# A change to a kernel

A Trainium2 kernel in raw Bass. Each change is traced through the code before it is run; then its result is given, and at the end why.

## The inputs

From the reference program:

~~~python
D_MODEL = 1024
BATCH = 1
SEQ = 1024
DEPTH = 1
DEC_BATCH = 8
DEC_SEQ = 4
PAST_LEN = 1024
PAGE_SIZE = 128
A_HEAD_DIM = 64
A_WIDTH = D_MODEL // 2
A_HEADS = A_WIDTH // A_HEAD_DIM
A_GROUPS = 2
A_HPG = A_HEADS // A_GROUPS
A_STATE = 64
A_CONV = 4
A_CONV_DIM = A_WIDTH + 2 * A_GROUPS * A_STATE
A_CHUNK = 128
B_CH = 16
B_WIDTH = D_MODEL // 2
B_GROUPS = B_WIDTH // B_CH
B_STATE = 64
C_HEAD_DIM = 64
C_WIDTH = D_MODEL // 2
C_HEADS = C_WIDTH // C_HEAD_DIM
C_KV_HEADS = 2
C_GQA = C_HEADS // C_KV_HEADS
C_KV_WIDTH = C_KV_HEADS * C_HEAD_DIM
WINDOW = 128
REL_BUCKETS = 32
REL_MAX_DIST = 128
D_FF = -(-8 * D_MODEL // (3 * 256)) * 256
N_BRANCH = 3
EPS = 1e-6
OFF_Z = 0
OFF_XBC = OFF_Z + A_WIDTH
OFF_DT = OFF_XBC + A_CONV_DIM
OFF_U = OFF_DT + A_HEADS
OFF_Q = OFF_U + B_WIDTH
OFF_K = OFF_Q + C_WIDTH
OFF_V = OFF_K + C_KV_WIDTH
OFF_GATE = OFF_V + C_KV_WIDTH
IN_COLS = OFF_GATE + N_BRANCH * D_MODEL
kernel_name = 'hybrid_ssd_s5_swa_step'
~~~

The reference program's inputs, by name, type and shape:

~~~text
x_prompt: float32 [1, 1024, 1024]
x_sample: float32 [8, 4, 1024]
state_ssd: float32 [1, 8, 8, 64, 64]
state_conv: float32 [1, 8, 3, 768]
state_s5_re: float32 [1, 8, 32, 64]
state_s5_im: float32 [1, 8, 32, 64]
cache_k: float32 [1, 8, 128, 2, 64]
cache_v: float32 [1, 8, 128, 2, 64]
norm1_w: float32 [1, 1024]
w_in: float32 [1, 1024, 5640]
conv_w: float32 [1, 4, 768]
conv_b: float32 [1, 768]
ssd_a_log: float32 [1, 8]
ssd_dt_bias: float32 [1, 8]
ssd_d: float32 [1, 8]
ssd_norm_w: float32 [1, 512]
s5_lam_re: float32 [1, 32, 64]
s5_lam_im: float32 [1, 32, 64]
s5_log_dt: float32 [1, 32]
s5_b_re: float32 [1, 32, 64, 16]
s5_b_im: float32 [1, 32, 64, 16]
s5_c_re: float32 [1, 32, 16, 64]
s5_c_im: float32 [1, 32, 16, 64]
s5_d: float32 [1, 32, 16]
s5_w_glu: float32 [1, 512, 1024]
attn_sinks: float32 [1, 8]
w_br_a: float32 [1, 512, 1024]
w_br_b: float32 [1, 512, 1024]
w_br_c: float32 [1, 512, 1024]
w_out: float32 [1, 1024, 1024]
norm2_w: float32 [1, 1024]
w_ffn_up: float32 [1, 1024, 5632]
w_ffn_down: float32 [1, 2816, 1024]
rel_bias: float32 [32, 8]
final_norm_w: float32 [1024]
~~~

## The kernel

This version passes the check below. Parts that the changes do not touch are left out, as marked.

~~~python
from contextlib import ExitStack
import math
import numpy as np
import concourse.bass as bass
from concourse import mybir
F32 = mybir.dt.float32
F32R = mybir.dt.float32r
BF16 = mybir.dt.bfloat16
ACT = mybir.ActivationFunctionType
ALU = mybir.AluOpType
AX = mybir.AxisListType
P = 128
D = 1024
SEQ = 1024
NSEQ, DSEQ = 8, 4
SMP = NSEQ * DSEQ
T = SEQ + SMP
KD = D // P
NBLK = SEQ // P
SUB = 8
CH = SEQ // SUB
CB = P // SUB
# ... lines 23 to 26 left out
CHUNKS = [(0, 384), (384, 384), (768, T - 768)]
NEG = -1e30
NBUCKET = 32
# ... lines 30 to 34 left out
UNIT0, TILE0, TILE_END = {}, {}, []
_u = _m = 0
for _name, _n, _per in STAGES:
    UNIT0[_name], TILE0[_name] = _u, _m
    for _ in range(_n):
        _m += _per
        _u += 1
        TILE_END.append(_m)
# ... lines 43 to 51 stand in the diff
    nf = np.maximum(n, 1).astype(np.float32)
    large = exact + (np.log(nf / np.float32(exact)) / np.float32(math.log(128 / exact))
                     * np.float32(NBUCKET - exact)).astype(np.int32)
    return np.where(n < exact, n, np.minimum(large, NBUCKET - 1))
PCOL = {}
def _fields():
    at = 0
# ... lines 59 to 66 left out
NPAR = _fields()
def shape_constants():
# ... lines 69 to 76 left out
    c["ones"] = np.ones((P, P))
    c["mask"] = np.where(c["tri"] > 0, 0.0, NEG)
    tri_s = ((bs[:, None] == bs[None, :]) & (ts[:, None] <= ts[None, :])).astype(np.float64)
# ... lines 80 to 94 stand in the diff
    hot[NBUCKET] = np.where(ok, 0.0, NEG)
    return c, hot
def build(nc, io):
    NG = 32
    NP = NG // 2
    UC = CH + 1 + 2 * NSEQ
    YC = CH + 1 + NSEQ
    top = ExitStack()
    ps_all = top.enter_context(nc.psum_tensor("ps", [P, 8, 512], F32))
    acc = [ps_all[:, n, :] for n in range(3)]
    bank = [ps_all[:, n, :] for n in range(8)]
    def sb(stack, name, shape, dt=F32):
        return stack.enter_context(nc.sbuf_tensor(name, shape, dt))
    def sem(name):
        return top.enter_context(nc.semaphore(name))
    HH = sb(top, "HH", [P, KD, T], F32R)
    HL = sb(top, "HL", [P, KD, T], F32R)
    WRAW = sb(top, "WRAW", [P, 2, 1024])
    WH = sb(top, "WH", [P, 2, 1024], F32R)
    WL = sb(top, "WL", [P, 2, 1024], F32R)
    GT = sb(top, "GT", [P, T])
    PRM = sb(top, "PRM", [P, NPAR])
    IDB = sb(top, "IDB", [P, P], BF16)
    MASKB = sb(top, "MASKB", [P, P], BF16)
    MASKSB = sb(top, "MASKSB", [SMP, SMP], BF16)
    ZERO = sb(top, "ZERO", [P, 1])
    RC = sb(top, "RC", [P, NBLK + 1])
    def prm(name, a=0, n=None):
        at, width = PCOL[name]
        return PRM[:, at + a:at + (width if n is None else a + n)]
    IDENT = prm("ident")
    ps5 = ExitStack()
# ... lines 127 to 145 stand in the diff
    OFF_re = sb(p1, "OFF_re", [P, NP, P])
    OFF_im = sb(p1, "OFF_im", [P, NP, P])
    STT = sb(p1, "STT", [P, 2, NP, P])
    KT = sb(p1, "KT", [P, NG, SUB, 16])
    U = sb(p1, "U", [P, NG, UC])
# ... lines 151 to 161 left out
    p1 = ExitStack()
    KTS = sb(p1, "KTS", [P, SUB, NG, 16])
    p1.close()
    p1 = ExitStack()
# ... lines 166 to 171 left out
    PU = sb(p2, "PU", [P, 8, T])
    PX = sb(p2, "PX", [P, 12, T])
    pc = ExitStack()
    pdt = ExitStack()
    DTT = sb(pdt, "DTT", [P, 10, 9, 8])
# ... lines 177 to 189 left out
    L = sb(pd, "L", [P, 8, P])
# ... lines 191 to 213 left out
    MT = PX[:, 10, 0:2 * 384].rearrange("p (a c) -> p a c", a=2)
# ... lines 215 to 234 left out
    def dma_sem(name):
        return sem("dma_" + name)
# ... lines 237 to 239 left out
    bsscr = nc.dram_tensor("bias_s_scratch", (8, BW_S), F32, kind="Internal").ap()
    N_OUT_TOTAL = 11 + 3 * KD
    LF = L[0:SMP, :, :].rearrange("p a b -> p (a b)")
    LS = LF[:, 0:512].rearrange("p (i h q) -> p i h q", i=2, h=8)
# ... lines 244 to 250 left out
    def softplus_and_cumsum(dve, do, sync, tt, ts, stt):
# ... lines 252 to 281 left out
        do(stt(f(5), f(5), 2.0, f(1), ALU.mult, ALU.add))
        sync()
# ... lines 284 to 289 stand in the diff
    acc_done = [sem(f"acc_done{n}") for n in range(3)]
    acc_free = [sem(f"acc_free{n}") for n in range(3)]
    sq_done, sq_used = sem("square_done"), sem("square_added")
# ... lines 293 to 298 stand in the diff
    kt_zero, tap_mm, tap_ev, s_kt = sem("kt_zeroed"), sem("taps_done"), sem("taps_evicted"), dma_sem("kt_shifted")
    stt_mm, stt_ev = sem("stt_transposed"), sem("stt_evicted")
# ... lines 301 to 319 left out
    s_bias = [dma_sem(f"bias_loaded{i}") for i in range(2)]
# ... lines 321 to 323 left out
    tp_mm, pt_ok, pv_mm, yc_ok = sem("probs_transposed"), sem("pt_ready"), sem("pv_done"), sem("y_c_ready")
    s_ks, ks_ok, s_vc, vn_mm, vn_ok = (dma_sem("k_cache"), sem("k_all_ready"), dma_sem("v_cache"),
# ... lines 326 to 332 stand in the diff
    rc_ok, rs_all = sem("rstd_by_token"), sem("rstd_spread")
    chain, row_tile = sem("dve_chain"), sem("row_tile_done")
    cn_sq, cn_add, cn_sum = sem("late_square_done"), sem("late_square_added"), sem("chunk_sum_done")
    cn_root, cn_rc, cn_rs = sem("chunk_root_done"), sem("chunk_rstd"), sem("chunk_rstd_spread")
# ... lines 337 to 343 stand in the diff
    def as_steps(a, n0, nb):
        return a[:, 0:SEQ].rearrange("p (s n c) -> p n s c", s=SUB, c=CB)[:, n0:n0 + nb]
    def as_blocks(a, nb):
# ... lines 347 to 354 stand in the diff
        def wait(eng, k):
            for n in range(3):
# ... lines 357 to 364 stand in the diff
             weight="norm2", stage="out"),
# ... lines 366 to 372 stand in the diff
        m = NORMS[q]
        for k in range(m["tiles"]):
            g = SQ_BASE[q] + k
            m["source_ready"](nc.scalar, k)
            if k >= 2:
                nc.scalar.wait_ge(sq_used, g - 1)
            nc.scalar.activation(m["sq"][k % 2][:], m["src"](k), ACT.Square).then_inc(sq_done, 1)
            if beside is not None:
# ... lines 381 to 392 stand in the diff
        g = SQ_BASE[q] + k
        dve.wait_ge(sq_done, g + 1)
        if k == 0:
            dve.tensor_copy(m["acc"][:], m["sq"][0][:]).then_inc(sq_used, 1)
        else:
            dve.wait_ge(sq_used, g)
            dve.tensor_tensor(m["acc"][:], m["acc"][:], m["sq"][k % 2][:], ALU.add).then_inc(sq_used, 1)
    def norm_sum_dve(q, first=0):
# ... lines 401 to 409 stand in the diff
        return bank[7 - n % 2][:, 496 + 4 * n:500 + 4 * n]
    def chunk_spread_at(n):
        return bank[6 + n % 2]
    def chunk_squares_act(q, n):
        m = NORMS[q]
        c0, w = CHUNKS[n]
        t0 = TILE0[m["stage"]]
        for k in LATE:
            nc.scalar.wait_ge(acc_free[n], t0 + k + 1)
# ... lines 419 to 421 left out
    def chunk_root_act(q, n):
        nc.scalar.wait_ge(cn_sum, 3 * (q - 2) + n + 1)
        parts = [(P, 3 * n, 3 * n + 3)] if n < 2 else [(P, 6, 8), (SMP, 8, 9)]
        for rows, a, b in parts:
            nc.scalar.activation(RC[0:rows, a:b], chunk_sums_at(n)[0:rows, a - 3 * n:b - 3 * n], ACT.Sqrt,
                                 bias=prm("eps")[0:rows], scale=1.0 / D).then_inc(cn_root, 1)
    def chunk_add_dve(q, n):
        m, dve = NORMS[q], nc.vector
        c0, w = CHUNKS[n]
# ... lines 431 to 442 left out
            dve.tensor_tensor(m["acc"][:, c0:c0 + w], m["acc"][:, c0:c0 + w], m["sq"][k % 2][:, c0:c0 + w],
                              ALU.add).then_inc(cn_add, 1)
    def chunk_recip_dve(q, n):
        dve = nc.vector
        dve.wait_ge(cn_root, 4 * (q - 2) + (n + 1 if n < 2 else 4))
        parts = [(P, 3 * n, 3 * n + 3)] if n < 2 else [(P, 6, 8), (SMP, 8, 9)]
        for rows, a, b in parts:
# ... lines 450 to 454 left out
            last = nc.tensor.matmul(chunk_sums_at(n)[0:w, j - 3 * n:j - 3 * n + 1], NORMS[q]["acc"][:, P * j:P * j + w],
                                    prm("ones", 0, 1), start=True, stop=True)
        last.then_inc(cn_sum, 1)
    def chunk_spread_pe(q, n):
# ... lines 459 to 465 left out
        last.then_inc(cn_rs, 1)
    def norm_sum_pe(q):
        m = NORMS[q]
        nc.tensor.wait_ge(sq_used, SQ_BASE[q] + m["tiles"])
        for j in range(NBLK + 1):
            w = P if j < NBLK else SMP
# ... lines 472 to 478 stand in the diff
                                    IDENT[0:w, 0:w], start=True, stop=True)
            if j % 3 == 2:
                last.then_inc(rs_all, 1)
    def pool_low(q, i):
        return q == 2 and i % 3 == 1
    def low_wait(eng, q, i):
        by_pool = sum(pool_low(q, x) for x in range(i + 1))
        eng.wait_ge(h_lo, HF_BASE[q] + i + 1 - by_pool)
        if by_pool:
            eng.wait_ge(h_lo_pool, by_pool)
    def norm_low_dve(q, i):
# ... lines 490 to 493 left out
        c0, w = CHUNKS[n]
        dve.wait_ge(h_hi, b + i + 1)
        dve.tensor_tensor(HL[:, k, c0:c0 + w], m["hf"][i % len(m["hf"])][:, 0:w], HH[:, k, c0:c0 + w].bitcast(F32),
                          ALU.subtract).then_inc(h_lo, 1)
    def norm_split_dve(q, i0=0, i1=3 * KD):
        m, dve = NORMS[q], nc.vector
        slots = len(m["hf"])
# ... lines 501 to 512 stand in the diff
                                     root, ALU.mult, ALU.mult).then_inc(hf_done, 1)
            if i >= 1:
                norm_low_dve(q, i - 1)
        if i1 == 3 * KD:
            norm_low_dve(q, i1 - 1)
    def norm_split_act(q, beside=None, i0=0, i1=3 * KD):
        m, b = NORMS[q], HF_BASE[q]
        for i in range(i0, i1):
            n, k = divmod(i, KD)
            c0, w = CHUNKS[n]
            nc.scalar.wait_ge(hf_done, b + i + 1)
            nc.scalar.copy(HH[:, k, c0:c0 + w], m["hf"][i % len(m["hf"])][:, 0:w]).then_inc(h_hi, 1)
            if beside is not None:
                beside(i)
    def y_dst(j):
        return PX[:, j, :] if j < 4 else PU[:, j - 4, :]
    ATTN_STEPS = [*range(NBLK), None, *range(NBLK, 2 * NBLK)]
    NSTEP = len(ATTN_STEPS)
# ... lines 531 to 558 stand in the diff
        sp.dma_start(WRAW[:, 0, :], io["w"][UNITS - 1]).then_inc(s_raw[0], 16)
        for n, (c0, w) in enumerate(CHUNKS):
            for k in range(0, KD, 2):
                sp.wait_ge(y_ok, KD * n + k + 1)
                sp.dma_start(io["y"][k][:, c0:c0 + w], X1[:, k, c0:c0 + w]).then_inc(s_out, 16)
        sp.wait_ge(s_out, 16 * N_OUT_TOTAL)
# ... lines 565 to 575 stand in the diff
                pool.wait_ge(acc_done[2], tiles_done)
            nc.gpsimd.tensor_tensor(WH[:, slot, :], WRAW[:, slot, :], bc(ZERO[:, 0:1], [P, 1024]),
                                    ALU.add).then_inc(w_hi, 1)
            pool.wait_ge(w_hi, lows_before + 1)
            nc.gpsimd.tensor_tensor(WL[:, slot, :], WRAW[:, slot, :], WH[:, slot, :].bitcast(F32),
                                    ALU.subtract).then_inc(split_ok, 1)
        def norm_lows():
            for i in range(3 * KD):
                if pool_low(2, i):
                    n, k = divmod(i, KD)
                    c0, w = CHUNKS[n]
                    pool.wait_ge(h_hi, HF_BASE[2] + i + 1)
                    nc.gpsimd.tensor_tensor(HL[:, k, c0:c0 + w], HF5[i % 6][:, 0:w], HH[:, k, c0:c0 + w].bitcast(F32),
                                            ALU.subtract).then_inc(h_lo_pool, 1)
# ... lines 590 to 603 stand in the diff
                split_apart(u)
                u += 1
# ... lines 606 to 613 stand in the diff
            pairs = (e - u) // 2
# ... lines 615 to 624 left out
    def _(pe):
        def mm3(out, k, slot, rh, rl, start, stop, apart=None):
            if apart is None:
                wh, wl = WH[:, slot, k * P:(k + 1) * P], WL[:, slot, k * P:(k + 1) * P]
            else:
                wh, wl = (a[:, k * P:(k + 1) * P] for a in high_low(apart))
            nc.tensor.matmul(out, wh, rl, start=start, stop=False)
            nc.tensor.matmul(out, wl, rh, start=False, stop=False)
            return nc.tensor.matmul(out, wh, rh, start=False, stop=stop)
# ... lines 634 to 642 left out
        def tile(no, slot, koff, nk, RH, RL, kbase=0, before=None, chunks=range(3), before_no=None):
# ... lines 644 to 653 left out
        def unit(u, slot, tiles):
            pe.wait_ge(split_ok, u + 1)
            for args, kw in tiles:
                tile(args[0], slot, *args[1:], **kw)
        def gate(g, chunks=range(3)):
            u = (UNIT0["gates1"] + g) if g < 12 else (UNIT0["gates2"] + g - 12)
            no = (TILE0["gates1"] + g) if g < 12 else (TILE0["gates2"] + g - 12)
            unit(u, u % 2, [((no, 0, KD, HH, HL), dict(chunks=chunks))])
# ... lines 662 to 666 left out
        def first_unit(name, before, pairs=4, nk=KD, RH=HH, RL=HL):
# ... lines 668 to 683 left out
        def first_pair(name, before):
            u, no = UNIT0[name], TILE0[name]
            pe.wait_ge(split_ok, u + 2)
            for n, (c0, w) in enumerate(CHUNKS):
                if no > 0:
                    pe.wait_ge(acc_free[n], no)
                for k in range(KD):
                    before(n, k)
                    for s in range(2):
                        last = mm3(acc_of(no + s, n)[:, 0:w], k, (u + s) % 2, HH[:, k, c0:c0 + w], HL[:, k, c0:c0 + w],
                                   k == 0, k == KD - 1, apart=u + s)
                        if k == KD - 1:
                            last.then_inc(acc_done[n], 1)
                    if (n, k) == (0, 4):
# ... lines 698 to 724 stand in the diff
            wt = (W_re, W_im)[i // 4]
# ... lines 726 to 732 stand in the diff
        pe.wait_ge(tap_ev, 1)
        for pr in range(NP):
# ... lines 735 to 891 left out
        def scores(p):
# ... lines 893 to 909 left out
            for i in range(4):
                at = (i % 2) * 256
# ... lines 912 to 918 left out
        gate(21, [1, 2])
# ... lines 920 to 926 stand in the diff
        for n in range(NBLK):
            nc.tensor.transpose(bank[6 + n // 4][:, (n % 4) * P:(n % 4 + 1) * P], blk(PX[:, 7, :], n), IDENT)
# ... lines 929 to 960 left out
        def pv(p):
# ... lines 962 to 965 left out
            if a is None:
                pe.wait_ge(s_vc, 16)
                for b in range(NSEQ):
                    for kv in range(2):
                        at = (2 * (b // 4) + kv) * P + 32 * (b % 4)
# ... lines 971 to 1013 left out
    def _(act):
# ... lines 1015 to 1020 left out
        def evict(no, dst):
            for n, (c0, w) in enumerate(CHUNKS):
                act.wait_ge(acc_done[n], no + 1)
                nc.scalar.copy(dst[:, c0:c0 + w], acc[n][:, 0:w]).then_inc(acc_free[n], 1)
        def evicted(no):
            for n in range(3):
                act.wait_ge(acc_free[n], no + 1)
        def gate(g):
            no = (TILE0["gates1"] + g) if g < 12 else (TILE0["gates2"] + g - 12)
            if g >= 1:
# ... lines 1031 to 1039 stand in the diff
        nc.scalar.activation(SF("mag"), SF("ar"), ACT.Exp).then_inc(mag_ok, 1)
# ... lines 1041 to 1079 stand in the diff
                           bank[5 + i % 2][:]).then_inc(stt_ev, 1)
        act.wait_ge(tap_mm, 1)
        act.wait_ge(kt_zero, 1)
        nc.scalar.copy(KTS[:, SUB - 1, :, :].rearrange("p g h -> p (g h)"), bank[7][:]).then_inc(tap_ev, 1)
# ... lines 1084 to 1090 stand in the diff
                pr = 4 * b + j
                act.wait_ge(y_ev, pr + 1)
# ... lines 1093 to 1129 left out
        for i, dst in enumerate(dests):
# ... lines 1131 to 1149 left out
        for n in range(NBLK + 1):
            smp = n == NBLK
            rows = SMP if smp else P
# ... lines 1153 to 1170 left out
            for h in range(8):
                dst = LS[:, 0, h, :] if smp else L[:, h, :]
                last = nc.scalar.activation(dst, bank[5 + h // 4][0:rows, (h % 4) * rows:(h % 4 + 1) * rows], ACT.Exp,
                                            bias=DTT[0:rows, 7, n, h:h + 1])
# ... lines 1175 to 1182 left out
        act.wait_ge(h_ok, NBLK + 1 + NSEQ)
# ... lines 1184 to 1188 left out
        outs_landed()
        act.wait_ge(yn_ok, 4)
# ... lines 1191 to 1198 stand in the diff
        def exps(p):
            act.wait_ge(sm_ok, p + 1)
# ... lines 1201 to 1214 left out
        def y_high(q):
            for j in range(4):
                src = [PU[:, j, :], PX[:, j, :], PU[:, 4 + j, :]][q]
# ... lines 1218 to 1285 left out
        for n, (c0, w) in enumerate(CHUNKS):
# ... lines 1287 to 1289 left out
        norm_squares_act(2, beside=lambda k: x_again(6 + k) if k < 2 else None)
# ... lines 1291 to 1294 left out
        norm_split_act(2, i1=3)
        chunk_squares_act(2, 2)
        norm_split_act(2, i0=3, i1=8)
        chunk_root_act(2, 2)
        norm_split_act(2, i0=8)
# ... lines 1300 to 1321 left out
        for n, (c0, w) in enumerate(CHUNKS):
# ... lines 1323 to 1327 left out
    def _(dve):
# ... lines 1329 to 1373 left out
        ts(SF("r"), SF("r"), PI, ALU.min, -PI, ALU.max).then_inc(red_pre, 1)
# ... lines 1375 to 1382 stand in the diff
        do(nc.vector.memset(PWA[:, 0, :, 0], 1.0))
        def unit(re, im):
            do(tt(t4[0], re, re))
            do(tt(t4[1], im, im))
            sync()
            do(tt(t4[0], t4[0], t4[1], ALU.add))
            sync()
            do(ts(t4[0], t4[0], -0.5, ALU.mult, 1.5, ALU.add))
            sync()
            do(tt(re, re, t4[0]))
            do(tt(im, im, t4[0]))
            sync()
# ... lines 1395 to 1422 left out
        do(tt(SF("f_re"), t4[0], SF("den")))
# ... lines 1424 to 1430 stand in the diff
        do(ts(BC[:, 3, :, :], BC[:, 3, :, :], -1.0, ALU.mult))
# ... lines 1432 to 1444 left out
        def combine(dst, a, x, b, y, op):
# ... lines 1446 to 1448 left out
            do(tt(v4(dst[:]), v4(dst[:]), tmp, op))
            sync()
# ... lines 1451 to 1459 stand in the diff
        sq(SF("q_re"), SF("q_im"), SF("cos"), SF("sin"))
        sq(SF("q2_re"), SF("q2_im"), SF("q_re"), SF("q_im"))
        sq(SF("up_re0"), SF("up_im0"), SF("q2_re"), SF("q2_im"))
        for lv in range(6):
            sq(SF(f"up_re{lv + 1}"), SF(f"up_im{lv + 1}"), SF(f"up_re{lv}"), SF(f"up_im{lv}"))
# ... lines 1465 to 1470 stand in the diff
        s3 = [P, NP, NSEQ]
# ... lines 1472 to 1667 left out
        for half in range(2):
            if half == 1:
                dve.wait_ge(ss_mm, NBLK + 4)
            else:
                dve.wait_ge(bt_ok, NBLK + 1)
            tt(BTM, bc(BT[0:SMP, :].unsqueeze(1), [SMP, 4, P]),
               bc(prm("seqmask", 4 * half, 4)[0:SMP, :].unsqueeze(2), [SMP, 4, P])).then_inc(btm_ok, 1)
            for b in range(4 * half, 4 * half + 4):
# ... lines 1676 to 1678 left out
                dve.wait_ge(ss_mm, NBLK + b + 1)
# ... lines 1680 to 1686 stand in the diff
        def maxima(p):
# ... lines 1688 to 1790 left out
        for n, (c0, w) in enumerate(CHUNKS):
# ... lines 1792 to 1905 left out
        at, n = PCOL[name]
# ... lines 1907 to 1941 left out
    ks = a["cache_k"][0].reshape(NSEQ, P, P).transpose(2, 0, 1)
# ... lines 1943 to 1949 left out
    io, arrays = {}, {}
    for name, v in ins.items():
        arrays["in_" + name] = _np.ascontiguousarray(v, dtype=f32)
        io[name] = nc.dram_tensor("in_" + name, v.shape, F32, kind="ExternalInput").ap()
    for name, shape in outs.items():
        io[name] = nc.dram_tensor("out_" + name, shape, F32, kind="ExternalOutput").ap()
# ... lines 1956 to 1974 left out
~~~

## The check

Each version is built for the chip and then run in the instruction-level simulator with its race detector on. The run must end, and the outputs must be finite and agree with the reference within bounds. A version can fail by a data race, a semaphore race, a deadlock, NaN or inf, wrong values, a read of memory that it has not written, or a refusal by the build. The simulator fills memory that was never written with NaN and refuses most reads of bytes that still belong to an earlier tile.

## Change 1, to the kernel above

~~~diff
--- before.py
+++ after.py
@@ -43,9 +43,9 @@
 UNITS = _u
 BW_P = CB * (2 * SUB - 1) * 2 * CB
 BW_S = DSEQ * (P + DSEQ)
-BW = BW_P + BW_S
-BHALF = BW // 2
-BSTEP = BHALF // 9
+BROUND = BW_P // 4
+BHALF = 264
+BW = 2 * BHALF
 def buckets(dist):
     n = np.maximum(dist, 0)
     exact = NBUCKET // 2
@@ -80,15 +80,8 @@
     c["tri_s"], c["negtri_s"], c["mask_s"] = tri_s, -tri_s, np.where(tri_s > 0, 0.0, NEG)
     c["seqmask"] = (bs[:, None] == np.arange(NSEQ)[None, :]).astype(np.float64)
     c["eps"] = np.full((P, 1), EPS)
-    cq = np.arange(CB)[:, None, None]
-    dl = np.arange(2 * SUB - 1)[None, :, None]
-    half, ck = np.arange(2)[None, :, None, None], np.arange(CB)[None, None, None, :]
-    cq, dl = cq[..., None], dl[:, None, :, :].transpose(0, 1, 2, 3)
-    dist_p = (SUB * (cq - ck) + P * (1 - half) + (SUB - 1) - dl).reshape(-1)
-    t = np.arange(DSEQ)[:, None]
-    k = np.arange(P + DSEQ)[None, :]
-    dist_s = (P + t - k).reshape(-1)
-    dist = np.concatenate([dist_p, dist_s])
+    col = np.arange(BHALF)
+    dist = np.concatenate([2 * P - 1 - col, P - 1 - col])
     ok = (dist >= 0) & (dist < P)
     hot = np.zeros((NBUCKET + 1, BW), np.float32)
     hot[buckets(dist), np.arange(BW)] = ok
@@ -127,19 +120,22 @@
     SP_ = sb(ps5, "SP", [P, 40, NG // 2])
     p0 = ExitStack()
     X0 = sb(p0, "X0", [P, KD, T])
-    SQ = sb(p0, "SQ", [P, 2, T])
-    ACC = sb(p0, "ACC", [P, T])
-    RS = sb(p0, "RS", [P, T])
+    UF = sb(p0, "UF", [P, 4, T])
     HF0 = sb(p0, "HF", [P, 2, 384])
     HF = [HF0[:, n, :] for n in range(2)]
     HOT = sb(p0, "HOT", [P, BHALF])
-    BTAB = sb(p0, "BTAB", [P, BHALF])
     RTAB = sb(p0, "RTAB", [P, 8])
+    BT8 = sb(p0, "BT8", [P, BHALF])
+    sb(p0, "padSQ", [P, 360])
+    SQ = sb(p0, "SQ", [P, 4, 384])
+    ACC = sb(p0, "ACC", [P, T])
+    WXH = sb(p0, "WXH", [P, 2, 1024], F32R)
+    WXL = sb(p0, "WXL", [P, 2, 1024], F32R)
     p0.close()
-    p1 = ExitStack()
-    sb(p1, "padUF", [P, 4 * NP * P])
-    UF = sb(p1, "UF", [P, 4, T])
-    p1.close()
+    p0 = ExitStack()
+    sb(p0, "padBTAB", [P, 5 * NP * P // 2])
+    BTAB = sb(p0, "BTAB", [P, BROUND + BW_S])
+    p0.close()
     p1 = ExitStack()
     W_re = sb(p1, "W_re", [P, NP, P])
     W_im = sb(p1, "W_im", [P, NP, P])
@@ -284,6 +280,9 @@
         dve.wait_ge(ea_ok, 1)
         tt(f(6), f(5), bc(DTT[:, 9, 0, :].unsqueeze(1), [P, 9, 8]), ALU.mult).then_inc(ap_ok, 1)
     s_par, s_x = dma_sem("params"), [dma_sem(f"x{k}") for k in range(KD)]
+    s_xc = [dma_sem("x_chunk1_first"), dma_sem("x_chunk1_last"), dma_sem("x_chunk2")]
+    pq_done, pq_used, pn_sum = sem("x_square_done"), sem("x_square_added"), sem("x_sum_done")
+    pn_root, pn_rc, pn_rs = sem("x_root_done"), sem("x_rstd"), sem("x_rstd_spread")
     s_hot = dma_sem("bucket_selection")
     s_raw = [dma_sem(f"weights{i}") for i in range(2)]
     consts_ok, split_ok = sem("consts_ok"), sem("weights_split")
@@ -293,6 +292,7 @@
     ns_done, rs_sq, rs_ok = sem("norm_sum_done"), sem("root_done"), sem("rstd_ready")
     hf_done, h_hi, h_lo = sem("h_full"), sem("h_high"), sem("h_low")
     bias_mm, bias_ev, s_bst = sem("bias_product"), sem("bias_evicted"), dma_sem("bias_stored")
+    bias_sp = sem("bias_spread")
     s_ust, s_uld, s_bc = dma_sem("u_stored"), dma_sem("u_loaded"), dma_sem("s5_params")
     u_zero, step_ok, ar_ok, mag_ok = sem("u_zeroed"), sem("s5_step"), sem("s5_ar"), sem("s5_mag")
     red_ok, sin_ok, w_ok, off_ok = sem("s5_angles"), sem("s5_sines"), sem("s5_W"), sem("s5_OFF")
@@ -326,7 +326,7 @@
                                        sem("v_new_transposed"), sem("v_new_ready"))
     yh_hi, yh_lo = sem("y_high"), sem("y_low")
     s_gt = [dma_sem(f"gate_loaded{i}") for i in range(2)]
-    mix_ok, mx_hi, mx_lo, s_x1 = sem("mix_added"), sem("mix_high"), sem("mix_low"), dma_sem("x_again")
+    mix_ok, mx_hi, mx_lo = sem("mix_added"), sem("mix_high"), sem("mix_low")
     f_hi, f_lo = sem("ffn_high"), sem("ffn_low")
     y_ok = sem("y_final")
     h_lo_pool = sem("h_low_by_pool")
@@ -337,7 +337,7 @@
     cn_used = sem("chunk_rstd_used")
     uscr = nc.dram_tensor("u_scratch", (512, T), F32, kind="Internal").ap()
     gscr = nc.dram_tensor("gelu_scratch", (512, T), F32, kind="Internal").ap()
-    bscr = nc.dram_tensor("bias_scratch", (8, BW), F32, kind="Internal").ap()
+    bscr = nc.dram_tensor("bias_scratch", (8, 2, BW_P // 2), F32, kind="Internal").ap()
     tscr = nc.dram_tensor("gate_scratch", (24, P, T), F32, kind="Internal").ap()
     def blk(a, n):
         return a[:, P * n:P * n + P]
@@ -347,8 +347,6 @@
         return a[:, 0:nb * P].rearrange("p (n s c) -> p n s c", s=SUB, c=CB)
     def bc(a, shape):
         return a.broadcast_to(shape)
-    def x_wait(eng, k):
-        eng.wait_ge(s_x[k], 16)
     def ssd_wait(eng, k):
         eng.wait_ge(ya_ok, NBLK + 1)
     def x1_wait(stage):
@@ -357,8 +355,7 @@
                 eng.wait_ge(acc_free[n], TILE0[stage] + k + 1)
         return wait
     NORMS = [
-        dict(tiles=KD, width=D, src=lambda k: X0[:, k, :], source_ready=x_wait, sq=[SQ[:, 0, :], SQ[:, 1, :]], acc=ACC, root=RS, hf=HF,
-             weight="norm1"),
+        dict(src=lambda k: X0[:, k, :], hf=HF, weight="norm1"),
         dict(tiles=4, width=512, src=lambda k: PX[:, k, :], source_ready=ssd_wait, sq=[ZQ, ZR], acc=ZA, root=ZR,
              hf=None, weight="ssd_norm"),
         dict(tiles=6, width=D, src=lambda k: X1[:, k, :], source_ready=x1_wait("out"), sq=[SQ5, GT], acc=AC5, hf=HF5,
@@ -366,7 +363,7 @@
         dict(tiles=6, width=D, src=lambda k: X1[:, k, :], source_ready=x1_wait("down3"), sq=[SQ5, GT], acc=AC5, hf=None,
              weight="normf", stage="down3"),
     ]
-    SQ_BASE = [0, 8, 12, 18]
+    SQ_BASE = [None, 0, 4, 10]
     LATE = (6, 7)
     HF_BASE = {0: 0, 2: 24}
     def norm_squares_act(q, beside=None):
@@ -381,12 +378,12 @@
                 beside(k)
     def norm_roots_act(q):
         m = NORMS[q]
-        nc.scalar.wait_ge(ns_done, q + 1)
+        nc.scalar.wait_ge(ns_done, 1)
         for rows, c0, c1 in ((P, 0, NBLK), (SMP, NBLK, NBLK + 1)):
             nc.scalar.activation(RC[0:rows, c0:c1], bank[3][0:rows, c0:c1], ACT.Sqrt, bias=prm("eps")[0:rows],
                                  scale=1.0 / m["width"]).then_inc(rs_sq, 1)
         for n, (c0, w) in enumerate(CHUNKS):
-            nc.scalar.wait_ge(rs_all, 3 * q + n + 1)
+            nc.scalar.wait_ge(rs_all, n + 1)
             nc.scalar.copy(m["root"][:, c0:c0 + w], bank[3 + n][:, 0:w]).then_inc(rs_ok, 1)
     def norm_add_dve(q, k):
         m, dve = NORMS[q], nc.vector
@@ -401,9 +398,92 @@
         m, dve = NORMS[q], nc.vector
         for k in range(first, m["tiles"]):
             norm_add_dve(q, k)
-        dve.wait_ge(rs_sq, 2 * q + 2)
+        dve.wait_ge(rs_sq, 2)
         for rows, c0, c1 in ((P, 0, NBLK), (SMP, NBLK, NBLK + 1)):
             dve.reciprocal(RC[0:rows, c0:c1], RC[0:rows, c0:c1]).then_inc(rc_ok, 1)
+    def u_bank(j, n):
+        return bank[j if n != 1 else (4, 7, 6, 5)[j]]
+    def x_square_at(n, k):
+        return (bank[5 + k % 2], bank[3 + 4 * (k % 2)], SQ[:, k % 4, :])[n][:, 0:CHUNKS[n][1]]
+    def x_sums_at(n):
+        return bank[4][:, 496 + 4 * n:500 + 4 * n]
+    def x_spread_at(n):
+        return bank[(4, 7, 5)[n]]
+    def x_full(i):
+        return bank[5 + i % 2] if i < KD else HF[i % 2]
+    def x_loaded(n, k):
+        return s_x[k] if n == 0 else s_xc[k // 4] if n == 1 else s_xc[2]
+    def x_squares_act(n, ks):
+        c0, w = CHUNKS[n]
+        for k in ks:
+            nc.scalar.wait_ge(x_loaded(n, k), (16, 64, 128)[n])
+            ring = 2 if n < 2 else 4
+            if k >= ring:
+                nc.scalar.wait_ge(pq_used, KD * n + k - ring + 1)
+            nc.scalar.activation(x_square_at(n, k), X0[:, k, c0:c0 + w], ACT.Square).then_inc(pq_done, 1)
+    def x_add_dve(n, ks):
+        dve = nc.vector
+        c0, w = CHUNKS[n]
+        for k in ks:
+            i = KD * n + k
+            dve.wait_ge(pq_done, i + 1)
+            if k == 0:
+                dve.tensor_copy(ACC[:, c0:c0 + w], x_square_at(n, k)).then_inc(pq_used, 1)
+            else:
+                dve.wait_ge(pq_used, i)
+                dve.tensor_tensor(ACC[:, c0:c0 + w], ACC[:, c0:c0 + w], x_square_at(n, k), ALU.add).then_inc(pq_used, 1)
+    def x_sums_pe(n):
+        nc.tensor.wait_ge(pq_used, KD * n + KD)
+        for j in chunk_blocks(n):
+            w = P if j < NBLK else SMP
+            last = nc.tensor.matmul(x_sums_at(n)[0:w, j - 3 * n:j - 3 * n + 1], ACC[:, P * j:P * j + w],
+                                    prm("ones", 0, 1), start=True, stop=True)
+        last.then_inc(pn_sum, 1)
+    def x_root_act(n):
+        nc.scalar.wait_ge(pn_sum, n + 1)
+        parts = [(P, 3 * n, 3 * n + 3)] if n < 2 else [(P, 6, 8), (SMP, 8, 9)]
+        for rows, a, b in parts:
+            nc.scalar.activation(RC[0:rows, a:b], x_sums_at(n)[0:rows, a - 3 * n:b - 3 * n], ACT.Sqrt,
+                                 bias=prm("eps")[0:rows], scale=1.0 / D).then_inc(pn_root, 1)
+    def x_recip_dve(n):
+        dve = nc.vector
+        dve.wait_ge(pn_root, (1, 2, 4)[n])
+        parts = [(P, 3 * n, 3 * n + 3)] if n < 2 else [(P, 6, 8), (SMP, 8, 9)]
+        for rows, a, b in parts:
+            dve.reciprocal(RC[0:rows, a:b], RC[0:rows, a:b]).then_inc(pn_rc, 1)
+    def x_spread_pe(n):
+        nc.tensor.wait_ge(pn_rc, (1, 2, 4)[n])
+        for j in chunk_blocks(n):
+            w = P if j < NBLK else SMP
+            last = nc.tensor.matmul(x_spread_at(n)[:, P * (j % 3):P * (j % 3) + w], bc(RC[0:w, j:j + 1], [w, P]),
+                                    IDENT[0:w, 0:w], start=True, stop=True)
+        last.then_inc(pn_rs, 1)
+    def x_low_dve(i):
+        n, k = divmod(i, KD)
+        c0, w = CHUNKS[n]
+        nc.vector.wait_ge(h_hi, i + 1)
+        nc.vector.tensor_tensor(HL[:, k, c0:c0 + w], x_full(i)[:, 0:w], HH[:, k, c0:c0 + w].bitcast(F32),
+                                ALU.subtract).then_inc(h_lo, 1)
+    def x_split_dve(i0, i1):
+        dve = nc.vector
+        for i in range(i0, i1):
+            n, k = divmod(i, KD)
+            c0, w = CHUNKS[n]
+            dve.wait_ge(pn_rs, n + 1)
+            if i >= 2:
+                dve.wait_ge(h_lo, i - 1)
+            dve.scalar_tensor_tensor(x_full(i)[:, 0:w], X0[:, k, c0:c0 + w], prm("norm1", k, 1), x_spread_at(n)[:, 0:w],
+                                     ALU.mult, ALU.mult).then_inc(hf_done, 1)
+            if k >= 1:
+                x_low_dve(i - 1)
+            if k == KD - 1:
+                x_low_dve(i)
+    def x_split_act(i0, i1):
+        for i in range(i0, i1):
+            n, k = divmod(i, KD)
+            c0, w = CHUNKS[n]
+            nc.scalar.wait_ge(hf_done, i + 1)
+            nc.scalar.copy(HH[:, k, c0:c0 + w], x_full(i)[:, 0:w]).then_inc(h_hi, 1)
     def chunk_blocks(n):
         return range(3 * n, 3 * n + 3)
     def chunk_sums_at(n):
@@ -472,7 +552,7 @@
             last = nc.tensor.matmul(bank[3][0:w, j:j + 1], m["acc"][:, P * j:P * j + w], prm("ones", 0, 1), start=True,
                                     stop=True)
         last.then_inc(ns_done, 1)
-        nc.tensor.wait_ge(rc_ok, 2 * q + 2)
+        nc.tensor.wait_ge(rc_ok, 2)
         for j in range(NBLK + 1):
             w = P if j < NBLK else SMP
             last = nc.tensor.matmul(bank[3 + j // 3][:, P * (j % 3):P * (j % 3) + w], bc(RC[0:w, j:j + 1], [w, P]),
@@ -501,12 +581,8 @@
         for i in range(i0, i1):
             n, k = divmod(i, KD)
             c0, w = CHUNKS[n]
-            if q == 2:
-                dve.wait_ge(cn_rs, n + 1)
-                root = chunk_spread_at(n)[:, 0:w]
-            else:
-                dve.wait_ge(rs_ok, 3 * q + n + 1)
-                root = m["root"][:, c0:c0 + w]
+            dve.wait_ge(cn_rs, n + 1)
+            root = chunk_spread_at(n)[:, 0:w]
             if i >= slots:
                 low_wait(dve, q, i - slots)
             dve.scalar_tensor_tensor(m["hf"][i % slots][:, 0:w], m["src"](k)[:, c0:c0 + w], prm(m["weight"], k, 1),
@@ -531,28 +607,50 @@
     def branch_at(p):
         return p - 1 if p >= 1 else None
     def acc_of(no, n):
+        if no == TILE0["gates1"]:
+            return bank[4 + n]
         return bank[3 + n] if no in (TILE0["up0"] + 1, TILE0["out"] + 7, TILE0["down3"] + 7) else acc[n]
     def high_low(u):
         if u in (UNIT0["up0"], UNIT0["up0"] + 1):
             f = 4 + u - UNIT0["up0"]
             return FH[:, f, 0:1024], FL[:, f, 0:1024]
+        if u in (2, 3):
+            return WXH[:, u - 2, :], WXL[:, u - 2, :]
         return WH[:, u % 2, :], WL[:, u % 2, :]
     block = top.enter_context(nc.Block())
     @block.sync
     def _(sp):
-        sp.dma_start(PRM[:], io["params"]).then_inc(s_par, 16)
-        for k in range(KD):
-            sp.dma_start(X0[:, k, :], io["x"][k]).then_inc(s_x[k], 16)
-        for u in range(2):
-            sp.dma_start(WRAW[:, u, :], io["w"][u]).then_inc(s_raw[u], 16)
+        def first_weights(u):
+            if u >= 2:
+                sp.wait_ge(split_ok, u - 1)
+            sp.dma_start(WRAW[:, u % 2, :], io["w"][u]).then_inc(s_raw[u % 2], 16)
+        def x_chunk(n):
+            c0, w = CHUNKS[n]
+            for k in range(KD):
+                sp.dma_start(X0[:, k, c0:c0 + w], io["x"][k][:, c0:c0 + w]).then_inc(x_loaded(n, k), 16)
+        first_weights(0)
+        x_chunk(0)
+        first_weights(1)
         sp.dma_start(HOT[:], io["hot"]).then_inc(s_hot, 16)
         sp.dma_start(RTAB[:], io["rtab"]).then_inc(s_hot, 16)
+        x_chunk(1)
+        first_weights(2)
+        x_chunk(2)
+        first_weights(3)
         sp.dma_start(BC[:], io["bc"]).then_inc(s_bc, 16)
         sp.dma_start(S0[:], io["s0"]).then_inc(s_bc, 16)
+        for u in (4, 5, 6):
+            first_weights(u)
+        sp.wait_ge(s_ust, 64)
+        sp.wait_ge(u_zero, 1)
+        for st in range(SUB):
+            sp.dma_start(U[st * 16:(st + 1) * 16, :, 0:CH],
+                         bass.AP(tensor=uscr.tensor, offset=st * CH, ap=[[T, 16], [16 * T, NG], [1, CH]])).then_inc(s_uld, 16)
+        first_weights(7)
         def weights(i, u, slot):
             sp.wait_ge(split_ok, u - 1)
             sp.dma_start(WRAW[:, slot, :], io["w"][bass.ds(u, 1)].rearrange("a p n -> (a p) n")).then_inc(s_raw[slot], 16)
-        with sp.Fori(1, UNITS // 2) as i:
+        with sp.Fori(4, UNITS // 2) as i:
             for slot in range(2):
                 weights(i, i * 2 + slot, slot)
         sp.wait_ge(split_ok, UNITS - 2)
@@ -565,11 +663,7 @@
     @block.gpsimd
     def _(pool):
         nc.gpsimd.memset(ZERO[:], 0.0).then_inc(consts_ok, 1)
-        pool.wait_ge(s_par, 16)
-        nc.gpsimd.tensor_copy(IDB[:], IDENT).then_inc(consts_ok, 1)
-        nc.gpsimd.tensor_copy(MASKB[:], prm("mask")).then_inc(consts_ok, 1)
-        nc.gpsimd.tensor_copy(MASKSB[:], prm("mask_s")[0:SMP, :]).then_inc(consts_ok, 1)
-        pool.wait_ge(consts_ok, 4)
+        pool.wait_ge(consts_ok, 1)
         def split(slot, loaded, lows_before, tiles_done):
             pool.wait_ge(s_raw[slot], loaded)
             if tiles_done is not None:
@@ -590,14 +684,15 @@
         def split_apart(u):
             wh, wl = high_low(u)
             pool.wait_ge(s_raw[u % 2], 16 * (u // 2 + 1))
-            pool.wait_ge(mx_lo, 3 * KD)
+            if u >= UNIT0["up0"]:
+                pool.wait_ge(mx_lo, 3 * KD)
             nc.gpsimd.tensor_tensor(wh, WRAW[:, u % 2, :], bc(ZERO[:, 0:1], [P, 1024]), ALU.add).then_inc(w_hi, 1)
             pool.wait_ge(w_hi, u + 1)
             nc.gpsimd.tensor_tensor(wl, WRAW[:, u % 2, :], wh.bitcast(F32), ALU.subtract).then_inc(split_ok, 1)
         u = 0
         while u < UNITS:
             need = [None if v < 2 else TILE_END[v - 2] for v in range(UNITS)]
-            apart = (UNIT0["up0"], UNIT0["up0"] + 1)
+            apart = (2, 3, UNIT0["up0"], UNIT0["up0"] + 1)
             for v in apart:
                 need[v + 2] = need[v]
             if u in apart:
@@ -606,8 +701,15 @@
                 if u == UNIT0["up0"] + 2:
                     norm_lows()
                 continue
+            if u == 6:
+                pool.wait_ge(acc_done[2], 4)
+                nc.gpsimd.memset(U[:, :, CH:UC], 0.0).then_inc(u_zero, 1)
+                pool.wait_ge(s_par, 16)
+                nc.gpsimd.tensor_copy(IDB[:], IDENT).then_inc(consts_ok, 1)
+                nc.gpsimd.tensor_copy(MASKB[:], prm("mask")).then_inc(consts_ok, 1)
+                nc.gpsimd.tensor_copy(MASKSB[:], prm("mask_s")[0:SMP, :]).then_inc(consts_ok, 1)
             e = u + 1
-            if u >= 2 and u + 1 < UNITS:
+            if u >= 6 and u + 1 < UNITS:
                 d = need[u + 1] - need[u]
                 while e < UNITS and e not in apart and need[e] - need[e - 1] == d:
                     e += 1
@@ -698,27 +800,59 @@
                         chunk_sums_pe(2, 2)
                     if (n, k) == (1, 1):
                         chunk_spread_pe(2, 2)
+        def bias_by_distance(half):
+            r = 64 * half
+            if half == 0:
+                pe.wait_ge(s_hot, 32)
+            nc.tensor.matmul(bank[2][r:r + 8, 0:BHALF], RTAB[r:r + NBUCKET + 1, :], HOT[r:r + NBUCKET + 1, :], start=True,
+                             stop=True).then_inc(bias_mm, 1)
+        def u_pair_first_chunk(j, beside):
+            pe.wait_ge(split_ok, j + 2)
+            c0, w = CHUNKS[0]
+            for k in range(KD):
+                pe.wait_ge(h_lo, k + 1)
+                for s in range(2):
+                    last = mm3(u_bank(j + s, 0)[:, 0:w], k, (j + s) % 2, HH[:, k, c0:c0 + w], HL[:, k, c0:c0 + w],
+                               k == 0, k == KD - 1, apart=j + s)
+                    if k == KD - 1:
+                        last.then_inc(acc_done[0], 1)
+                if k in beside:
+                    beside[k]()
+        def u_chunk(j, n):
+            c0, w = CHUNKS[n]
+            if n == 2:
+                pe.wait_ge(acc_free[0], j + 1)
+            if (n, j) == (1, 3):
+                pe.wait_ge(hf_done, 3 * KD)
+            for k in range(KD):
+                if j == 0:
+                    pe.wait_ge(h_lo, KD * n + k + 1)
+                last = mm3(u_bank(j, n)[:, 0:w], k, j % 2, HH[:, k, c0:c0 + w], HL[:, k, c0:c0 + w], k == 0, k == KD - 1,
+                           apart=j)
+            last.then_inc(acc_done[n], 1)
         pe.wait_ge(s_par, 16)
-        norm_sum_pe(0)
-        pe.wait_ge(s_hot, 32)
-        for i in range(18):
-            half, q = divmod(i, 9)
-            if i >= 2:
-                pe.wait_ge(bias_ev, i - 1)
-            r = 64 * half
-            nc.tensor.matmul(bank[6 + i % 2][r:r + 8, 0:BSTEP], RTAB[r:r + NBUCKET + 1, :],
-                             HOT[r:r + NBUCKET + 1, q * BSTEP:(q + 1) * BSTEP], start=True, stop=True).then_inc(bias_mm, 1)
+        x_sums_pe(0)
+        x_spread_pe(0)
+        u_pair_first_chunk(0, {2: lambda: bias_by_distance(0), 4: lambda: bias_by_distance(1), 6: lambda: x_sums_pe(1)})
+        pe.wait_ge(bias_ev, 2)
+        u_pair_first_chunk(2, {0: lambda: x_spread_pe(1), 5: lambda: x_sums_pe(2)})
         for j in range(4):
-            unit(j, j % 2, [((j, 0, KD, HH, HL),
-                             dict(before=(lambda n, k: pe.wait_ge(h_lo, 8 * n + k + 1)) if j == 0 else None))])
+            u_chunk(j, 1)
+            if j == 0:
+                x_spread_pe(2)
+        for j in range(4):
+            u_chunk(j, 2)
+        pe.wait_ge(acc_free[1], 4)
+        gate(0)
         pe.wait_ge(w_ok, 1)
-        pe.wait_ge(bias_ev, 18)
         for pr in range(NP):
             for part, wt in ((0, W_re), (1, W_im)):
                 last = nc.tensor.matmul(bank[7][:, pr * 32:(pr + 1) * 32], wt[:, pr, :],
                                         CDG[:, part, pr, :, :].rearrange("p e h -> p (e h)"),
                                         start=(part == 0), stop=(part == 1))
         last.then_inc(tap_mm, 1)
+        for n in range(3):
+            pe.wait_ge(acc_free[n], TILE0["gates1"] + 1)
         for i in range(8):
             if i >= 2:
                 pe.wait_ge(stt_ev, i - 1)
@@ -726,7 +860,6 @@
             for j in range(4):
                 last = nc.tensor.transpose(bank[5 + i % 2][:, j * P:(j + 1) * P], wt[:, 4 * (i % 4) + j, :], IDENT)
             last.then_inc(stt_mm, 1)
-        gate(0)
         gate(1)
         pe.wait_ge(stt_ev, 8)
         pe.wait_ge(s_uld, 16 * 16)
@@ -920,7 +1053,7 @@
         pe.wait_ge(h_ok, NBLK + 1 + NSEQ)
         norm_sum_pe(1)
         gate(22)
-        pe.wait_ge(rs_ok, 6)
+        pe.wait_ge(rs_ok, 3)
         scores(0)
         gate(23)
         pe.wait_ge(ye_ok, NBLK + 1)
@@ -1031,9 +1164,12 @@
                 act.wait_ge(s_gst, 16 * g)
             for n, (c0, w) in enumerate(CHUNKS):
                 act.wait_ge(acc_done[n], no + 1)
-                nc.scalar.activation(GT[:, c0:c0 + w], acc[n][:, 0:w], ACT.Tanh, scale=0.5).then_inc(acc_free[n], 1)
+                nc.scalar.activation(GT[:, c0:c0 + w], acc_of(no, n)[:, 0:w], ACT.Tanh, scale=0.5).then_inc(acc_free[n], 1)
+                if g == 0 and n == 1:
+                    load_u()
             evicted(no)
             act.dma_start(tscr[g], GT[:]).then_inc(s_gst, 16)
+        act.dma_start(PRM[:], io["params"]).then_inc(s_par, 16)
         act.wait_ge(s_par, 16)
         nc.scalar.activation(SF("step"), prm("log_dt"), ACT.Exp).then_inc(step_ok, 1)
         act.wait_ge(ar_ok, 1)
@@ -1041,39 +1177,78 @@
         act.wait_ge(red_ok, 1)
         nc.scalar.activation(SF("sin"), SF("r"), ACT.Sin)
         nc.scalar.activation(SF("cos"), SF("r2"), ACT.Sin).then_inc(sin_ok, 1)
-        norm_squares_act(0)
-        norm_roots_act(0)
-        def bias_row(i):
-            if i < 18:
-                half, q = divmod(i, 9)
-                r = 64 * half
-                act.wait_ge(bias_mm, i + 1)
-                nc.scalar.copy(BTAB[r:r + 8, q * BSTEP:(q + 1) * BSTEP], bank[6 + i % 2][r:r + 8, 0:BSTEP]).then_inc(bias_ev, 1)
-        norm_split_act(0, beside=bias_row)
-        act.wait_ge(h_lo, 24)
-        act.wait_ge(bias_ev, 18)
-        act.dma_start(bscr[:, 0:BHALF], BTAB[0:8, :]).then_inc(s_bst, 16)
-        act.dma_start(bscr[:, BHALF:BW_P], BTAB[64:72, 0:BW_P - BHALF]).then_inc(s_bst, 16)
-        act.dma_start(bsscr, BTAB[64:72, BW_P - BHALF:BHALF]).then_inc(s_bst, 16)
+        def bias_rows(half):
+            r = 64 * half
+            act.wait_ge(bias_mm, half + 1)
+            nc.scalar.copy(BT8[r:r + 8, :], bank[2][r:r + 8, 0:BHALF]).then_inc(bias_ev, 1)
+        def bias_spread(rnd):
+            if rnd == 0:
+                act.wait_ge(bias_ev, 2)
+                act.wait_ge(hf_done, 3 * KD)
+            else:
+                act.wait_ge(s_bst, 48)
+            for q in range(CB // 2):
+                cq = CB // 2 * rnd + q
+                for half in range(2):
+                    r = 64 * half
+                    dst = BTAB[r:r + 8, q * (2 * SUB - 1) * CB:(q + 1) * (2 * SUB - 1) * CB]
+                    at = 120 - SUB * cq
+                    for dl0, n in ((0, SUB), (SUB, SUB - 1)):
+                        src = BT8[r:r + 8, at + dl0:at + dl0 + SUB * CB].rearrange("h (c d) -> h d c", d=SUB)[:, 0:n, :]
+                        last = nc.scalar.copy(dst.rearrange("h (d c) -> h d c", c=CB)[:, dl0:dl0 + n, :], src)
+            if rnd == 0:
+                for t in range(DSEQ):
+                    last = nc.scalar.copy(BTAB[0:8, BROUND + t * (P + DSEQ):BROUND + (t + 1) * (P + DSEQ)],
+                                          BT8[0:8, P - 1 - t:2 * P - 1 - t + DSEQ])
+            last.then_inc(bias_sp, 1)
+            act.wait_ge(bias_sp, rnd + 1)
+            for half in range(2):
+                act.dma_start(bscr[:, half, rnd * BROUND:(rnd + 1) * BROUND],
+                              BTAB[64 * half:64 * half + 8, 0:BROUND]).then_inc(s_bst, 16)
+            if rnd == 0:
+                act.dma_start(bsscr, BTAB[0:8, BROUND:BROUND + BW_S]).then_inc(s_bst, 16)
+        def evict_u(j, n):
+            c0, w = CHUNKS[n]
+            nb = min(w // P, NBLK - c0 // P)
+            act.wait_ge(acc_done[n], j + 1)
+            last = nc.scalar.copy(as_steps(UF[:, j, :], c0 // P, nb), as_blocks(u_bank(j, n), nb))
+            if w > nb * P:
+                last = nc.scalar.copy(UF[:, j, SEQ:T], u_bank(j, n)[:, nb * P:w])
+            last.then_inc(acc_free[n], 1)
+        def load_u():
+            act.wait_ge(s_ust, 64)
+            act.wait_ge(u_zero, 1)
+            for t in range(DSEQ):
+                src = bass.AP(tensor=uscr.tensor, offset=SEQ + t * NSEQ, ap=[[T, 16], [16 * T, NG], [1, NSEQ]])
+                act.dma_start(U[t * 16:(t + 1) * 16, :, CH + 1:YC], src).then_inc(s_uld, 16)
+                act.dma_start(U[(t + 4) * 16:(t + 5) * 16, :, YC:UC], src).then_inc(s_uld, 16)
+        x_squares_act(0, range(KD))
+        x_squares_act(1, range(4))
+        x_root_act(0)
+        x_split_act(0, 4)
+        x_squares_act(1, range(4, KD))
+        bias_rows(0)
+        x_split_act(4, 6)
+        bias_rows(1)
+        x_split_act(6, 8)
+        x_root_act(1)
+        x_squares_act(2, range(4))
+        x_split_act(8, 12)
+        x_squares_act(2, range(4, KD))
+        x_split_act(12, 16)
+        x_root_act(2)
+        x_split_act(16, 24)
         for j in range(4):
-            for n, (c0, w) in enumerate(CHUNKS):
-                nb = min(w // P, NBLK - c0 // P)
-                act.wait_ge(acc_done[n], j + 1)
-                last = nc.scalar.copy(as_steps(UF[:, j, :], c0 // P, nb), as_blocks(acc[n], nb))
-                if w > nb * P:
-                    last = nc.scalar.copy(UF[:, j, SEQ:T], acc[n][:, nb * P:w])
-                last.then_inc(acc_free[n], 1)
-            evicted(TILE0["u"] + j)
+            evict_u(j, 0)
+        bias_spread(0)
+        for j in range(4):
+            evict_u(j, 1)
+        bias_spread(1)
+        for j in range(4):
+            evict_u(j, 2)
+            act.wait_ge(acc_free[2], j + 1)
             act.dma_start(uscr[j * P:(j + 1) * P, :], UF[:, j, :]).then_inc(s_ust, 16)
-        act.wait_ge(s_ust, 64)
-        act.wait_ge(u_zero, 1)
-        for s in range(SUB):
-            act.dma_start(U[s * 16:(s + 1) * 16, :, 0:CH],
-                          bass.AP(tensor=uscr.tensor, offset=s * CH, ap=[[T, 16], [16 * T, NG], [1, CH]])).then_inc(s_uld, 16)
-        for t in range(DSEQ):
-            src = bass.AP(tensor=uscr.tensor, offset=SEQ + t * NSEQ, ap=[[T, 16], [16 * T, NG], [1, NSEQ]])
-            act.dma_start(U[t * 16:(t + 1) * 16, :, CH + 1:YC], src).then_inc(s_uld, 16)
-            act.dma_start(U[(t + 4) * 16:(t + 5) * 16, :, YC:UC], src).then_inc(s_uld, 16)
+        gate(0)
         for i in range(8):
             act.wait_ge(stt_mm, i + 1)
             nc.scalar.copy(STT[:, i // 4, 4 * (i % 4):4 * (i % 4) + 4, :].rearrange("p a b -> p (a b)"),
@@ -1084,7 +1259,7 @@
         act.wait_ge(tap_ev, 1)
         for t in range(SUB - 1):
             act.dma_start(KTS[0:(t + 1) * 16, t, :, :], KTS[(SUB - 1 - t) * 16:P, SUB - 1, :, :]).then_inc(s_kt, 16)
-        for g in range(4):
+        for g in range(1, 4):
             gate(g)
         for b in range(4):
             for j in range(4):
@@ -1191,8 +1366,8 @@
         def load_bias(half):
             for s in range(SUB):
                 act.dma_start(BIAS[s * CB:(s + 1) * CB, :, half * P:half * P + P],
-                              bass.AP(tensor=bscr.tensor, offset=(SUB - 1 - s + half * (2 * SUB - 1)) * CB,
-                                      ap=[[(2 * SUB - 1) * 2 * CB, CB], [BW, 8], [1, P]])).then_inc(s_bias[half], 16)
+                              bass.AP(tensor=bscr.tensor, offset=half * (BW_P // 2) + (SUB - 1 - s) * CB,
+                                      ap=[[(2 * SUB - 1) * CB, CB], [BW_P, 8], [1, P]])).then_inc(s_bias[half], 16)
         load_bias(1)
         gate(22)
         load_bias(0)
@@ -1375,8 +1550,18 @@
         dve.wait_ge(red_pre, 1)
         sync()
         dve.sem_inc(red_ok, 1)
-        norm_sum_dve(0)
-        norm_split_dve(0)
+        x_add_dve(0, range(KD))
+        x_add_dve(1, range(4))
+        x_recip_dve(0)
+        x_split_dve(0, 4)
+        x_add_dve(1, range(4, KD))
+        x_split_dve(4, 8)
+        x_recip_dve(1)
+        x_split_dve(8, 12)
+        x_add_dve(2, range(KD))
+        x_split_dve(12, 16)
+        x_recip_dve(2)
+        x_split_dve(16, 24)
         dve.wait_ge(mag_ok, 1)
         dve.wait_ge(sin_ok, 1)
         t4 = [TS4[:, i, :, 0] for i in range(4)]
@@ -1424,7 +1609,6 @@
         do(tt(SF("f_im"), t4[2], SF("den")))
         sync()
         dve.wait_ge(s_bc, 32)
-        dve.wait_ge(bias_mm, 18)
         rt = [OFF_re[:, 2 * i:2 * i + 2, :].rearrange("p a b -> p (a b)").rearrange("p (a h) -> p a h", h=16) for i in range(4)]
         cmul(BC[:, 0, :, :], BC[:, 1, :, :], BC[:, 0, :, :], BC[:, 1, :, :],
              bc(SF("f_re").unsqueeze(2), [P, NP, 16]), bc(SF("f_im").unsqueeze(2), [P, NP, 16]), rt)
@@ -1451,9 +1635,7 @@
         combine(W_re, pdr, b_re, pdi, b_im, ALU.subtract)
         combine(W_im, pdr, b_im, pdi, b_re, ALU.add)
         dve.sem_inc(w_ok, 1)
-        dve.wait_ge(s_bst, 48)
         do(nc.vector.memset(HST[:], 0.0))
-        nc.vector.memset(U[:, :, CH:UC], 0.0).then_inc(u_zero, 1)
         def sq(o_re, o_im, re, im):
             cmul(o_re, o_im, re, im, re, im, t4)
             unit(o_re, o_im)
@@ -1465,6 +1647,7 @@
         for a, b in (("mag2", "mag"), ("mag4", "mag2"), ("mag8", "mag4")):
             do(tt(SF(a), SF(b), SF(b)))
             sync()
+        dve.wait_ge(s_bst, 80)
         combine(OFF_re, c_re, par, nc_im, pai, ALU.add)
         combine(OFF_im, nc_im, par, c_re, pai, ALU.subtract)
         dve.sem_inc(off_ok, 1)
@@ -1680,7 +1863,7 @@
                 tt(H0[:, b, :, :], H0[:, b, :, :], bank[(3, 4)[b % 2]][:, 0:256].rearrange("p (k d) -> p k d", d=HD),
                    ALU.add).then_inc(h_ok, 1)
         norm_sum_dve(1)
-        dve.wait_ge(rs_ok, 6)
+        dve.wait_ge(rs_ok, 3)
         for k in range(4):
             stt(PX[:, k, :], PX[:, k, :], prm("ssd_norm", k, 1), ZR[:], ALU.mult, ALU.mult).then_inc(yn_ok, 1)
         dve.wait_ge(s_bias[1], 8 * 16)
~~~

### Trace

1. Hunks in order.
 - Constants: BROUND = 1920, BHALF = 264, and `dist` now has one entry per distance in each half.
 - SBUF: p0 is re-laid with UF, SQ, ACC, BT8, WXH and WXL. BTAB is its own overlay.
 - Semaphores: `s_xc`, `pq_*`, `pn_*` and `bias_sp` are new. The NORMS bases are renumbered.
 - Helpers `x_*` use banks 3 to 7. `u_bank` is new and `acc_of` is changed.
 - SP: x is loaded by chunk, weights 0 to 7 by hand, and U's main loads move here.
 - Pool: U memset and mask copies move to u == 6, and units 2 and 3 are split apart.
 - PE: the u stage runs chunk by chunk, and gate(0) moves earlier in banks 4 to 6.
 - ACT: params DMA, bias spread and evictions by chunk.
 - DVE: interleaved adds and splits, and `s_bst` 80 before the OFF combines.
 - The bias scratch is re-indexed.

2. SBUF bytes from the start of p0.
 - p0: X0 0–33792, UF –50688, HF –53760, HOT –54816, RTAB –54848, BT8 –55904, pad –57344, SQ –63488, ACC –67712, WXH –75904, WXL –84096.
 - p1: W_re 0, W_im 8192, OFF_re 16384, OFF_im 24576, STT 32768, KT 49152, U 65536–84096.
 - BTAB is 20480–30272. The `rt` scratch is the first 4096 bytes of OFF_re, ending at 20480, so it does not touch BTAB.
 - BTAB lies over X0. ACT writes it after `act.wait_ge(hf_done, 3 * KD)`, a count DVE gives only after waiting for ACT's own squares through `pq_done`. The OFF combines wait for 80 = 5 stores × 16. These overlays hold.

3. U over ACC, WXH and WXL: does the memset hit live weights? `pool.wait_ge(acc_done[2], 4)` follows the last u matmul. SP's U loads wait `u_zero` 1 and `s_ust` 64. STT over UF is written after gate(0), whose `load_u` waits `s_ust` 64. Placement of `KTS` and of `combine`'s scratch is left out.

4. Bias indexing. `at = 120 - 8cq`, so the column is 120 − 8cq + dl + 8ck and the distance is 255 − col = 128 + 8(cq − ck) + 7 − dl, the old formula. The highest end of the slices from `at` is 120 + 8 + 128 = 256, below 264. The sample rows give 128 + t − k, also as before. The load offset `half * (BW_P // 2) + (SUB - 1 - s) * CB` with steps 240 and 7680 matches the store. Values agree.

5. DMA counts. `s_x[k]` receives one chunk-0 load, `s_xc[0]` and `s_xc[1]` four each (64), `s_xc[2]` eight (128). Each wait asks for the full sum. `bias_spread(1)` waits 48 before rewriting BTAB, which is three full stores. No partial count can satisfy these.

6. Weights. Units 2 and 3 go to WXH/WXL. need[4] = 1 and need[5] = 2, so Pool overwrites WH slot 0 after `acc_done[2]` 1, the end of unit 0's chunk 2. SP loads unit 6 after `split_ok` 5 and unit 7 after U. The Fori starts at 4, that is units 8 and 9. No cycle appears.

7. Progress. PE's first pair needs h_lo 1 to 8, which DVE gives from spread(0). Spread(1) at k = 0 of the second pair needs `pn_rc` 2, after ACT's root(1). Sums(2) at k = 5 needs `pq_used` 24, and the chunk-2 adds follow x_split_dve(8, 12), which needs only spread(1). Spread(2) follows u_chunk(0, 1), which needs h_lo 16, given before recip(2). The chain ends.

8. Banks for squares and full values. Chunk-0 squares alternate banks 5 and 6, with ACT waiting `pq_used` k − 1, so writer and reader are in different banks. Chunk 1 alternates 3 and 7. `x_full` for i < 8 alternates 5 and 6 behind h_lo i − 1. Bias halves share bank 2 but sit in rows 0–7 and 64–71, different quadrants. The second pair takes banks 2 and 3 after `bias_ev` 2 and after sums(1) waited for `pq_used` 16. DVE takes one PSUM input in each instruction.

9. Bank 4 holds spread(0) and all three sums. Can sums(1) write while DVE reads spread(0)? It follows the k = 6 matmuls, which waited h_lo 7. DVE issues full(7) before low(6), and its queue is strict FIFO, so the spread reads are over. Sums(2) is after spread(1), hence after root(1). Both are ordered.

10. Is root(2) finished with bank 4 before u writes there? `u_bank(0, 1)` is bank 4, because (4, 7, 6, 5)[0] = 4. `u_chunk(0, 1)` waits only `pe.wait_ge(h_lo, KD * n + k + 1)`, values 9 to 16. ACT reads `x_sums_at(2)`, bank 4 columns 504–506, in `x_root_act(2)`, after `x_split_act(12, 16)`. DVE gives h_lo 9 to 16 in x_split_dve(8, 12) and (12, 16), before `x_recip_dve(2)`, the only consumer of `pn_root` 4.

11. Following that schedule: ACT copies 14, copies 15, then runs the two root activations. DVE's low(14) needs h_hi 15, and low(15) needs h_hi 16. PE runs k = 6 after low(14) and k = 7 after low(15), three matmuls of 384 columns each into bank 4 columns 0–383. Those matmuls and the ACT reads both follow h_hi 15 or 16 with no edge between them. The columns are disjoint, so values survive in a byte view. The Trainium skill's PSUM page says engines must be kept apart by bank and quadrant, disjoint columns of one bank included, and that ScalarE reading against a TensorE write is a collision. All quadrants are touched: rows 0–127 in the first root, rows 0–31 in the second.

12. Remaining banks. Bank 7 is rewritten by u_chunk(1, 1) after h_lo 16, past all reads of spread(1). Spread(2) in bank 5 is guarded by `pe.wait_ge(hf_done, 3 * KD)` before u_chunk(3, 1). Chunk 2 in banks 0–3 waits `acc_free[0]` j + 1. Gate(0) in banks 4–6 waits `acc_free[1]` 4. The transposes in banks 5 and 6 wait for gate(0)'s evictions. Only bank 4 lacks such a wait.

13. Weighing: space, counts, indexing and progress hold where printed. The one open place is ACT's root(2) reading bank 4 while u_chunk(0, 1) accumulates in bank 4, unordered on every schedule and probably overlapping in time. The forecast is a PSUM bank conflict reported as a data race. The remaining doubt is whether disjoint columns of one bank are reported, along with the unprinted overlays.

Verdict before the run: it fails with a data race (chance of passing: 36 in 100).

### Result

The version failed with a data race.

~~~text
PsumBankConflict: PSUM bank conflict (core 0): Activation READ(ps) and the earlier PE WRITE(ps) both use PSUM bank 4, partitions 0-31, and nothing orders them: the earlier instruction is PE instruction #127 and engine Activation is only synchronized with PE instructions through #101.
Prior Instruction I-584 :  PE Matmult out=[dt.float32@ps_set+2048:[[4096, 128], [1, 384]]] in=[dt.float32r@HH_set+4608:[[8448, 128], [1, 384]], dt.float32r@WL_set+512:[[2048, 128], [1, 128]]] start_tensor_calc=False stop_tensor_calc=False tile_size=(128, 128) tile_position=(0, 0) 
Current Instruction I-8147 : ACT Activation wait:S[x_sum_done]>=3 out=[dt.float32@RC_set+6:[[9, 128], [1, 2]]] in=[dt.float32@ps_set+2552:[[4096, 128], [1, 2]], dt.float32@PRM_set+744:[[915, 128], [1, 1]], 0.0009765625, 0] func=ActivationFunctionType.Sqrt  update:S[x_root_done]++1
~~~

## Trying a fix

Steps 10 and 11 already found this fault. The ACT Sqrt waiting for x_sum_done 3 is root(2), reading bank 4; PE instruction #127 is a u_chunk(0, 1) matmul, and Activation knows PE only through #101. PE must wait for both final roots, pn_root 4, before that chunk.

~~~diff
--- before.py
+++ after.py
@@ -837,4 +837,5 @@
         pe.wait_ge(bias_ev, 2)
         u_pair_first_chunk(2, {0: lambda: x_spread_pe(1), 5: lambda: x_sums_pe(2)})
+        pe.wait_ge(pn_root, 4)
         for j in range(4):
             u_chunk(j, 1)
~~~

Four is the full count of pn_root, reached only when both activations of root(2) have read bank 4. They need pn_sum 3, issued earlier by PE, and copies through 15, which need only spread(1), so no cycle forms. The other banks were recounted and each handover has a wait. No space or increment changes. The doubt is a fault hidden behind this one, in the unprinted overlays of KTS or the scratch of combine. Chance of passing: 77 in 100.

The patched version passed the check.

The run confirms that one wait closes the conflict without a deadlock; the patched version was not run on a chip. It cures the fault, but gives up an overlap: `u_chunk(0, 1)` can no longer start at `h_lo` 9 beside ACT's later copies. The forecast's "which need only spread(1)" is false: copies 12 to 15 also follow ACT's chunk 2 squares, which wait for `s_xc[2]` 128 and `pq_used` up to 20.

## Why change 1 failed

Two engines may not use one PSUM bank and quadrant unordered, even in disjoint columns. `pn_sum` orders ACT's read after the sums, but nothing ordered PE's next write after that read. Before the change, the first norm's roots read `bank[3]` while the u tiles went to `acc`, banks 0 to 2.

A chip can be harmed: the Trainium skill's PSUM page measures a TensorE write against a ScalarE read in one bank and quadrant, disjoint columns included, as an error with mostly wrong read data when they overlap. On a chip this kernel was not run.

The trace in hindsight. The forecast was right. Step 10 decided it, naming both instructions and the missing edge; step 11 applied the bank × quadrant rule. Step 11 worked with k = 6 and 7, while the pair reported is k = 4, equally unordered.

Step 7 is false in "which needs only spread(1)": `x_split_dve(8, 12)` also waits for `h_hi`, up to 11 through `x_low_dve(10)`, so it needs ACT's copies, themselves behind the first four chunk 2 squares. The chain still ends, as the patched version shows.

The result settles step 13's doubt: disjoint columns of one bank are reported. The patched version's pass also clears the other overlays in the simulator. Step 3 left the placement of `KTS` and of the scratch in `combine` open, as left out.

To carry over. When small sums share a PSUM bank with a later matmul output, look for an edge from the last ScalarE or VectorE read of those sums to the first later matmul into the same bank and quadrant; disjoint columns do not separate them, as the PSUM page states.
